# A change to a kernel

A Trainium2 kernel in Tile. Each change is traced through the code before it is run; then its result is given, and at the end why.

## The inputs

From the reference program:

~~~python
D_MODEL = 1024
BATCH = 1
SEQ = 512
DEPTH = 1
N_META = 16
POOL_WIDTH = D_MODEL // 2
POOL_WINDOWS = (2, 4, 8, 16)
POOL_GROUP = POOL_WIDTH // len(POOL_WINDOWS)
N_HEADS = 8
HEAD_DIM = 64
ATTN_WIDTH = N_HEADS * HEAD_DIM
Q_BLOCK = 128
RMS_EPS = 1e-6
IN_SIZES = (POOL_WIDTH, POOL_WIDTH, ATTN_WIDTH, ATTN_WIDTH, ATTN_WIDTH, ATTN_WIDTH, N_HEADS, D_MODEL, D_MODEL)
N_IN = 2 * POOL_WIDTH + 4 * ATTN_WIDTH + N_HEADS + 2 * D_MODEL
CHUNK = 64
TOKEN_BLOCK = 128
EPS = 1e-6
SB_HEADS = 8
SB_HEAD_DIM = 64
SB_WIDTH = SB_HEADS * SB_HEAD_DIM
MLA_HEADS = 8
MLA_NOPE_DIM = 64
MLA_ROPE_DIM = 32
MLA_QK_DIM = MLA_NOPE_DIM + MLA_ROPE_DIM
MLA_V_DIM = 64
MLA_Q_RANK = 384
MLA_KV_RANK = 256
MLA_WIDTH = MLA_HEADS * MLA_V_DIM
ROPE_THETA = 10000.0
MIX_WIDTH = SB_WIDTH + MLA_WIDTH
IN_SPLITS = (SB_WIDTH, 2 * SB_WIDTH, 3 * SB_WIDTH,
             3 * SB_WIDTH + MLA_Q_RANK,
             3 * SB_WIDTH + MLA_Q_RANK + MLA_KV_RANK)
PEER_HEADS = 8
PEER_N_KEYS = 128
def setup_inputs(seed=0):
    out = dict(first_inputs(seed))
    for name, value in second_inputs(seed + 1).items():
        if name != "x":
            out[name + "_2"] = value
    return out
def setup_inputs(seed=0):
    import zlib
    import numpy as np
    out = dict(_drawn_inputs(seed))
    spreads = {}
    factors = {'norm_g': 5.179,
     'attn_norm_2': 2.85,
     'cq_norm_2': 5.763,
     'ckv_norm_2': 3.749,
     'q_norm_2': 5.486,
     'k_norm_2': 6.265,
     'sb_out_norm_2': 5.436,
     'mla_out_norm_2': 5.411,
     'ffn_norm_2': 8.0,
     'peer_w_q_2': 5.318,
     'peer_sub_keys_2': 5.292,
     'peer_u_2': 5.856,
     'peer_v_2': 5.298}
    for name, (base, spread) in spreads.items():
        noise = np.random.default_rng([zlib.crc32(name.encode()), seed]).standard_normal(out[name].shape)
        drawn = base * np.exp(spread * noise) if base else spread * noise
        out[name] = __import__('jax').numpy.asarray(drawn.astype(out[name].dtype))
    for name, factor in factors.items():
        out[name] = (out[name] * factor).astype(out[name].dtype)
    return out
~~~

## The kernel

This version passes the check below. Parts that the changes do not touch are left out, as marked.

~~~python
import math
from contextlib import ExitStack
import numpy as np
import concourse.bass as bass
import concourse.tile as tile
from concourse import mybir
from concourse._compat import with_exitstack
F32 = mybir.dt.float32
F32R = mybir.dt.float32r
BF16 = mybir.dt.bfloat16
I32 = mybir.dt.int32
F16 = mybir.dt.float16
# ... lines 13 to 16 left out
PSUM = bass.MemoryType.PSUM
T = 512
TT = 4
D = 1024
KD = 8
NM = 16
H = 8
# ... lines 24 to 27 left out
INV_FREQ = [float(np.float32(1.0) / np.float32(10000.0 ** (j * 2.0 / 32.0))) for j in range(16)]
# ... lines 29 to 39 left out
def run_all(*gens):
    gens = [g for g in gens if g is not None]
    while gens:
        for g in list(gens):
            try:
                next(g)
            except StopIteration:
                gens.remove(g)
def drain(g):
    for _ in g:
        pass
@with_exitstack
def hybrid_mla_peer_kernel(ctx: ExitStack, tc: tile.TileContext, x, meta, gains, rows, bforget, wf, w1v, w1u, poolw,
                           wup, wout, pos, w2v, w2u, wcq, wckv, wuq, wukv, wo, wpq, skT, uT, peer_u, peer_v, out, stop=None):
    nc = tc.nc
# ... lines 55 to 62 stand in the diff
    ctx.enter_context(tc.manual_schedule())
    def bank(tag, bufs):
        return ps.tile([128, 512], F32, name=tag, tag=tag, bufs=bufs)
    def mm_bank():
        return bank("mm", 2)
    ident = glob.tile([128, 128], F32, name="ident")
    gain = glob.tile([128, NGAIN], F32, name="gain")
    mhalf = glob.tile([128, 8], F32, name="mhalf")
    bf_t = glob.tile([8, 1], F32, name="bf_t")
    xres = px.tile([128, TT, D], F32, name="xres", tag="xres")
    pA = ctx.enter_context(tc.tile_pool(name="pA", bufs=1))
    strmB = ctx.enter_context(ExitStack())
    pB = strmB.enter_context(tc.tile_pool(name="pB", bufs=1))
# ... lines 76 to 79 left out
    G.memset(ident, 1.0)
    G.affine_select(ident, ident, pattern=[[1, 128]], compare_op=OP.is_equal, fill=0.0, base=0, channel_multiplier=-1)
    G.memset(mhalf, -0.5)
    identb, mask_c, mask_s, mask_k = [pB.tile([128, 128], BF16, name=n) for n in ("identb", "mask_c", "mask_s", "mask_k")]
    junkb = pB.tile([128, D], BF16, name="junkb")
    stream = []
    for arr, n in ((w1v, 4), (w1u, 16), (wup, 4), (wout, 4), (w2v, 2), (w2u, 4), (wcq, 2), (wckv, 2), (wuq, 2), (wukv, 1),
                   (wo, 4), (wpq, 8)):
        for i in range(n):
            stream.append(arr[i])
# ... lines 90 to 100 left out
    def split_next():
        i = st["split"]
        if i < len(stream):
            r, n = raws.pop(i)
            hi = strm.tile([128, 2048], F32R, name="whi", tag="whi")
            lo = strm.tile([128, 2048], F32R, name="wlo", tag="wlo")
            S.activation(hi[:, :n], r[:, :n], AF.Copy)
# ... lines 108 to 110 left out
    def unit(k, n):
        i = st["use"]
        st["use"] += 1
        while st["split"] <= i:
            split_next()
            load_next()
        hi, lo = splits.pop(i)
        pat = "p (k n) -> p k n"
        return (hi[:, :k * n].rearrange(pat, k=k), lo[:, :k * n].rearrange(pat, k=k))
    def ahead():
        if st["split"] <= st["use"]:
            split_next()
            load_next()
    def mm3(o, L, R, start, stop):
        PE.matmul(o, L[0], R[0], start=start, stop=False)
        PE.matmul(o, L[0], R[1], start=False, stop=False)
        PE.matmul(o, L[1], R[0], start=False, stop=stop)
    def split_evac(hi, lo, src):
        S.activation(hi, src, AF.Copy)
        V.tensor_tensor(lo, src, hi.bitcast(F32), op=OP.subtract)
    def row_of(dst, name, eng=None):
        o, w = ROWS[name]
        (eng or nc.scalar).dma_start(dst, rows[:, o:o + w].to_broadcast([dst.shape[0], w]))
# ... lines 134 to 139 left out
    def col_of(pool, src, n, p=128):
        ss = small.tile([128, 1], F32, name="ss", tag="ss")
        S.activation(junkb[:p, :n], src, AF.Square, accum_out=ss[:p])
        return rstd_from_ss(ss[:p], n, p)
    def sel_of(pair, k, sl):
        return (pair[0][:, k, sl], pair[1][:, k, sl])
    def tok(tt):
        return slice(tt * 128, (tt + 1) * 128)
    def t_tile(u, m, rhs, nk, n=512, o=None):
        o = mm_bank() if o is None else o
        for k in range(nk):
            mm3(o[:, :n], sel_of(u, k, slice(m * 128, (m + 1) * 128)), rhs(k), k == 0, k == nk - 1)
        return o
    def mm_group(o, lhs, u, nk, k0=0, total=None):
        total = nk if total is None else total
        for k in range(nk):
            mm3(o, lhs(k0 + k), (u[0][:, k, :], u[1][:, k, :]), k0 + k == 0, k0 + k == total - 1)
    def tr_tile(src, cols, name="mm", bufs=2):
        b = bank(name, bufs)
        for i, c in enumerate(cols):
            PE.transpose(b[:, tok(i)], src[:, c * 128:(c + 1) * 128], ident)
        return b
    def tail(out_tile, a, b, c, tr, ev, after):
        ahead()
# ... lines 164 to 171 left out
    def weave(main, fill, rate):
        due = 0.0
        for _ in main:
            due += rate
            while due >= 1.0:
                next(fill, None)
                due -= 1.0
        for _ in fill:
            pass
# ... lines 181 to 198 left out
    with ExitStack() as c1:
# ... lines 200 to 287 left out
        V.tensor_tensor(wf2[1], wf_t, wf2[0].bitcast(F32), op=OP.subtract)
# ... lines 289 to 302 left out
        hx = lambda k: (hT[0][:, k, :], hT[1][:, k, :])
# ... lines 304 to 349 left out
        S.activation(fa, fa, AF.Exp, scale=-1.0)
        S.activation(fa, fa, AF.Ln, bias=1.0)
        V.tensor_scalar(fz, fz, -1.0, 0.0, op0=OP.mult, op1=OP.max)
        V.tensor_tensor_scan(C, fz, fa, 0.0, op0=OP.add, op1=OP.add)
# ... lines 354 to 359 left out
        for uu in range(2):
# ... lines 361 to 374 left out
        for uu in range(2):
# ... lines 376 to 384 left out
        def half_tile(u, m, rhs, o, part, nk=8):
            for k in range(part * nk // 2, (part + 1) * nk // 2):
                mm3(o, sel_of(u, k, slice(m * 128, (m + 1) * 128)), rhs(k), k == 0, k == nk - 1)
        def fill1():
# ... lines 389 to 404 left out
            for g in range(4):
# ... lines 406 to 410 left out
                while w < 2 << g:
                    w2 = t1([128, 528], "ws", bufs=2)
# ... lines 413 to 444 left out
        scs, sums = {}, {}
# ... lines 446 to 449 left out
        def meta_scores():
            for par in range(2):
                mi = mm_bank()
                pr = slice(64 * par, 64 * par + 64)
# ... lines 454 to 458 left out
        def att_a(qt, g):
            n = 128 * (qt + 1)
            sc = tB([128, 4, 528], "sc", tag="sc")
            sm = small.tile([128, 4], F32, name="sum1", tag="sum1")
# ... lines 463 to 467 left out
            for hh in range(4):
                h = 4 * g + hh
                pr = slice(64 * (h % 2), 64 * (h % 2) + 64)
# ... lines 471 to 474 left out
                V.tensor_tensor_reduce(sc[:, hh, n0:16 + n], s[:, :w], cb[:, h, n0:16 + n], -1.0,
                                       mnm[:, h:h + 1] if qt == 3 else big, op0=OP.add, op1=OP.min,
                                       accum_out=mn2[:, hh:hh + 1])
                S.activation(sc[:, hh, 0:16 + n], sc[:, hh, 0:16 + n], AF.Exp, scale=-1.0,
                             bias=mn2[:, hh:hh + 1], accum_out=sm[:, hh:hh + 1])
                yield
        def att_b(qt, g):
            n = 128 * (qt + 1)
            sc, sm = scs.pop((qt, g)), sums.pop((qt, g))
# ... lines 484 to 492 left out
            av = bank("av", 1)
            for hh in range(4):
                pt = bank("pt", 2)
                for j in range(qt + 1):
                    PE.transpose(pt[:, tok(j)], sc[:, hh, 16 + j * 128:16 + (j + 1) * 128], ident)
                pts = t1([128, 512], "pts", bufs=2)
# ... lines 499 to 506 left out
            zs = zz[:, qt, g * 256:(g + 1) * 256].rearrange("p (h d) -> p h d", h=4)
# ... lines 508 to 510 left out
        def attention1():
            steps = [(qt, g) for qt in range(4) for g in range(2)]
            prev = None
            for s in steps + [None]:
# ... lines 515 to 517 left out
                while done < 2:
                    done = 0
                    for gg in (ga, gb):
                        try:
                            next(gg)
# ... lines 523 to 526 left out
        weave(attention1(), fill1(), 0.45)
# ... lines 528 to 533 left out
        for uu in range(4):
            u = unit(8, 256)
            for m in range(2):
                o = t_tile(u, m, hx, 8)
                if m == 0:
                    ahead()
                S.activation(ga_t[:, 2 * uu + m, :], o, AF.Tanh, scale=0.5)
            c = uu
            b = bank("s" if c % 2 else "pt", 2)
            for tt in range(TT):
                PE.transpose(b[:, tok(tt)], zz[:, tt, c * 128:(c + 1) * 128], ident)
# ... lines 545 to 551 left out
        for uu in range(4):
            u = unit(8, 256)
            up = (u[0][:, 0:4, :], u[1][:, 0:4, :])
            ua = (u[0][:, 4:8, :], u[1][:, 4:8, :])
            for m in range(2):
                d = 2 * uu + m
                o2 = t_tile(ua, m, yax, 4, o=bank("pt", 2))
                o = t_tile(up, m, ypx, 4, o=bank("s", 2))
                if m == 0:
                    ahead()
                m1 = t1([128, 512], "th", bufs=2)
                m2 = t1([128, 512], "pts", bufs=2)
# ... lines 564 to 566 left out
                S.activation(mg[0][:, d, :], m1, AF.Copy, scale=0.5)
                V.scalar_tensor_tensor(mg[1][:, d, :], m1, 0.5, mg[0][:, d, :].bitcast(F32), op0=OP.mult, op1=OP.subtract)
        for tt in range(TT):
            nc.scalar.dma_start(xres[:, tt, :], x[tok(tt), :])
        h2 = (tA([128, 8, T], "h2_hi", F32R, tag="qk"), tA([128, 8, T], "h2_lo", F32R, tag="vz"))
        xs = tA([128, TT, D], "xs", tag="cb")
        sv = tB([128, 4, T], "sv", tag="ut")
        rr = glob.tile([128, TT, 2], F32, name="rr")
        ssq = {tt: small.tile([128, 2, 2], F32, name="ssq", tag="ssq") for tt in range(TT)}
        def add_half(tt, n, a):
            d = xres[:, tt, n * 512:(n + 1) * 512]
            V.tensor_tensor(d, d, a, op=OP.add)
            S.activation(junkb[:, :512], d, AF.Square, accum_out=ssq[tt][:, n, 0:1])
            V.tensor_tensor(d, d, frow[:, n * 512:(n + 1) * 512], op=OP.mult)
            S.activation(junkb[:, :512], d, AF.Square, accum_out=ssq[tt][:, n, 1:2])
        uv2 = []
        def last1(one, acc):
# ... lines 584 to 592 left out
            def c_(tt):
                for n in range(2):
                    sl = slice(n * 512, (n + 1) * 512)
                    V.scalar_tensor_tensor(xs[:, tt, sl], xres[:, tt, sl], rr[:, tt, 1:2], n2row[:, sl],
                                           op0=OP.mult, op1=OP.mult)
            def tr_(tt):
                names = (("mm", 2), ("mm", 2)) if tt % 2 == 0 else (("av", 1), ("mi", 1))
                bks[tt] = [tr_tile(xs[:, tt, :], range(4 * kk, 4 * kk + 4), *names[kk]) for kk in range(2)]
            def ev_(tt):
                for kk in range(2):
                    sl = (slice(None), slice(4 * kk, 4 * kk + 4), tok(tt))
                    split_evac(h2[0][sl], h2[1][sl], bks[tt][kk].rearrange("p (k t) -> p k t", k=4))
            vacc = []
            def after(tt):
                if tt == 0:
                    uv2.append(unit(4, 512))
                vacc.append(bank("s" if tt % 2 else "pt", 2))
                mm_group(vacc[tt][:, :], lambda k: sel_of(h2, k, tok(tt)), uv2[0], 4, 0, 8)
                if tt == 1:
                    ahead()
                if tt < 3:
                    return
                u = unit(4, 512)
                for t in range(TT):
                    mm_group(vacc[t][:, :], lambda k: sel_of(h2, k, tok(t)), u, 4, 4, 8)
                    if t == 0:
                        ahead()
                    S.copy(sv[:, t, :], vacc[t])
            tail(one, lambda tt: add_half(tt, 1, acc[tt]), b_, c_, tr_, ev_, after)
        for _ in tok_proj(lambda k, sl: sel_of(mg, k, sl), lambda tt, a: add_half(tt, 0, a), last1):
            pass
        for tt in range(TT):
            S.activation(xres[:, tt, :], xres[:, tt, :], AF.Copy, scale=rr[:, tt, 0:1])
    if stop == 1:
        for tt in range(TT):
            nc.sync.dma_start(out[tok(tt), :], xres[:, tt, :])
        return
    with ExitStack() as c2:
        p2 = c2.enter_context(tc.tile_pool(name="p2", bufs=1))
        def t2(shape, name, dt=F32, tag=None, bufs=None):
            return p2.tile(shape, dt, name=name, tag=tag or name, bufs=bufs)
# ... lines 634 to 647 stand in the diff
        row_of(mrow, "qk")
        crow = t2([128, 640], "crow")
        row_of(crow, "ckv")
        posf = t2([128, TT], "posf")
        V.tensor_copy(posf, posi)
# ... lines 653 to 659 stand in the diff
        cs = t2([128, 2, TT, 16], "cs")
        rn = t2([128, TT, 16], "rn")
        C1, C2 = 6.28125, 0.0019350051879882812
        C3 = 2.0 * math.pi - C1 - C2
        MAGIC = 12582912.0
        for w in range(2):
            d = cs[:, w]
            V.tensor_scalar(rn, ang, 1.0 / (2.0 * math.pi), 0.25 if w == 0 else 0.0, op0=OP.mult, op1=OP.add)
            V.tensor_scalar(rn, rn, MAGIC, MAGIC, op0=OP.add, op1=OP.subtract)
            V.scalar_tensor_tensor(d, rn, -C1, ang, op0=OP.mult, op1=OP.add)
            V.scalar_tensor_tensor(d, rn, -C2, d, op0=OP.mult, op1=OP.add)
            V.scalar_tensor_tensor(d, rn, -C3, d, op0=OP.mult, op1=OP.add)
            if w == 0:
                V.tensor_scalar(d, d, math.pi / 2.0, None, op0=OP.add)
            V.tensor_scalar(d, d, 3.1415925, -3.1415925, op0=OP.min, op1=OP.max)
# ... lines 675 to 681 stand in the diff
        ck2 = t2([128, 2, 2, T], "ck2", F32R, tag="ck")
        krot = t2([128, TT, 32], "krot")
        sspe = t2([128, TT], "sspe")
        mqk = {}
        def rope_ops(dst, src, tt, heads):
            c = cs[:, 0, tt, :].unsqueeze(1).to_broadcast([128, heads, 16])
            s = cs[:, 1, tt, :].unsqueeze(1).to_broadcast([128, heads, 16])
            ra = t2([128, 8, 16], "ra", bufs=2)[:, :heads]
            rb = t2([128, 8, 16], "rb", bufs=2)[:, :heads]
            a, b = src[:, :, 0:16], src[:, :, 16:32]
            G.tensor_tensor(ra, a, c, op=OP.mult)
            G.tensor_tensor(rb, b, s, op=OP.mult)
            ra2 = t2([128, 8, 16], "ra", bufs=2)[:, :heads]
            rb2 = t2([128, 8, 16], "rb", bufs=2)[:, :heads]
            G.tensor_tensor(ra2, a, s, op=OP.mult)
            G.tensor_tensor(rb2, b, c, op=OP.mult)
            G.tensor_tensor(dst[:, :, 0:16], ra, rb, op=OP.subtract)
            G.tensor_tensor(dst[:, :, 16:32], ra2, rb2, op=OP.add)
        def prep():
            cn = {}
            lat = lambda tt: (lambda k: sel_of(h2, k, tok(tt)))
            def cq_tile(us, tt):
                o = mm_bank()
                mm_group(o[:, :384], lat(tt), us[0], 4, 0, 8)
                if tt == 3:
                    ahead()
                yield
                mm_group(o[:, :384], lat(tt), us[1], 4, 4, 8)
# ... lines 710 to 715 left out
            def ck_tile(us, tt):
                o = mm_bank()
                mm_group(o[:, :288], lat(tt), us[0], 4, 0, 8)
                if tt == 3:
                    ahead()
                yield
                mm_group(o[:, :288], lat(tt), us[1], 4, 4, 8)
                S.activation(junkb[:, :32], o[:, 256:288], AF.Square, accum_out=sspe[:, tt:tt + 1])
# ... lines 724 to 730 left out
            def c_T(which, dst, tt):
                src = cn.pop((which, tt))
                nk = src.shape[1] // 128
                b = tr_tile(src, range(nk))
                split_evac(dst[:, 0, :, tok(tt)], dst[:, 1, :, tok(tt)], b[:, :nk * 128].rearrange("p (k t) -> p k t", k=nk))
                yield
            def uq_half(us, tt, n):
# ... lines 738 to 740 left out
                o = mm_bank()
                mm_group(o[:, :384], lambda k: (cq2[:, 0, k, tok(tt)], cq2[:, 1, k, tok(tt)]), us[n], 3)
# ... lines 743 to 750 left out
            def q_norm(tt):
                q = cn["qn", tt]
                ss8 = small.tile([128, 8], F32, name="ss8", tag="ss8")
                V.tensor_reduce(ss8, cn.pop(("ss", tt)), axis=AX.X, op=OP.add)
# ... lines 755 to 759 left out
            def uk_half(u, tt, n):
# ... lines 761 to 763 left out
                o = mm_bank()
                for k in range(2):
                    mm3(o, (ck2[:, 0, k, tok(tt)], ck2[:, 1, k, tok(tt)]), sel_of(u, k, slice(n * 512, (n + 1) * 512)),
# ... lines 767 to 772 left out
                V.tensor_copy(mv[:, tt, n * 256:(n + 1) * 256].rearrange("p (h d) -> p h d", h=4), ov[:, :, 64:128])
# ... lines 774 to 776 left out
            def k_norm(tt):
                kn = cn["kn", tt]
                ss8 = small.tile([128, 8], F32, name="ss8", tag="ss8")
                V.tensor_reduce(ss8, cn.pop(("ss", tt))[:, :, 0:64], axis=AX.X, op=OP.add)
# ... lines 781 to 787 left out
            def heads_T(which, tt, hg):
                if which not in mqk:
                    mqk[which] = tA([96, 8, T], "m" + which, tag="qk" if which == "qn" else "vz")
                src, dst = cn[which, tt], mqk[which]
                b = mm_bank()
                for hh in range(4):
                    PE.transpose(b[:96, tok(hh)], src[:, 4 * hg + hh, :], ident)
                bv = b[:96, :].rearrange("p (h t) -> p h t", h=4)
                (S.copy if hg else V.tensor_copy)(dst[:, 4 * hg:4 * hg + 4, tok(tt)], bv)
                yield
            us = [unit(4, 384), unit(4, 384)]
            lo_eng["e"] = G
            for tt in range(TT):
                yield from cq_tile(us, tt)
            us = [unit(4, 288), unit(4, 288)]
            for tt in range(TT):
                yield from c_T("q", cq2, tt)
            for tt in range(TT):
                yield from ck_tile(us, tt)
            us = [unit(3, 384), unit(3, 384)]
            for tt in range(TT):
                yield from c_T("k", ck2, tt)
            yield from uq_half(us, 0, 0)
            yield from uq_half(us, 0, 1)
            for tt in range(1, TT):
                if tt == 3:
                    yield from heads_T("qn", 0, 0)
                    yield from heads_T("qn", 0, 1)
                nq = q_norm(tt - 1)
                next(nq)
                yield from uq_half(us, tt, 0)
                if tt == 3:
                    lo_eng["e"] = V
                    ahead()
                yield from nq
                yield from uq_half(us, tt, 1)
            u = unit(2, 1024)
            nq = q_norm(3)
            next(nq)
            yield from heads_T("qn", 1, 0)
            yield from heads_T("qn", 1, 1)
            yield from nq
            yield from heads_T("qn", 2, 0)
            yield from heads_T("qn", 2, 1)
            yield from uk_half(u, 0, 0)
            yield from uk_half(u, 0, 1)
            nk = k_norm(0)
            next(nk)
            yield from heads_T("qn", 3, 0)
            yield from uk_half(u, 1, 0)
            yield from nk
            yield from heads_T("qn", 3, 1)
            yield from uk_half(u, 1, 1)
            for tt in (1, 2, 3):
                nk = k_norm(tt)
                next(nk)
                yield from heads_T("kn", tt - 1, 0)
                if tt < 3:
                    yield from uk_half(u, tt + 1, 0)
                yield from nk
                yield from heads_T("kn", tt - 1, 1)
                if tt < 3:
                    yield from uk_half(u, tt + 1, 1)
                if tt == 2:
                    ahead()
            yield from heads_T("kn", 3, 0)
            yield from heads_T("kn", 3, 1)
        def z_bank(i):
# ... lines 856 to 902 stand in the diff
                    V.tensor_scalar(ms[i][:, :w], zs[i][:, :w], 0.0, None, op0=OP.max)
                    S.activation(es[i][:, :w], es[i][:, :w], AF.Exp, scale=-1.0)
# ... lines 905 to 936 stand in the diff
        row_of(mix, "mix")
        row_of(frow2, "ffn")
        mxs = (tB([128, 4, T], "mxs_hi", F32R, tag="sc"), tB([128, 4, T], "mxs_lo", F32R, tag="sc"))
        mxm = (tB([128, 4, T], "mxm_hi", F32R, tag="ut"), t2([128, 4, T], "mxm_lo", F32R, tag="cq"))
        todo = []
        keep = {}
        def o_norm(src, key, half, dst, tt):
            def n0():
                keep[key] = col_of(p2, src, T)
            def n1():
                V.scalar_tensor_tensor(src, src, keep.pop(key), mix[:, half * 512:(half + 1) * 512], op0=OP.mult, op1=OP.mult)
            def n2():
                b = tr_tile(src, range(4), "mi", 1)
# ... lines 950 to 992 stand in the diff
                        V.reciprocal(rs, sm[qt])
                        V.tensor_tensor(ml.rearrange("p (h d) -> p h d", h=8), av.rearrange("p (h d) -> p h d", h=8),
                                        rs.unsqueeze(2).to_broadcast([128, 8, 64]), op=OP.mult)
                        todo.extend(o_norm(ml, ("m", qt), 1, mxm, qt))
                yield
        for qt in range(TT):
            todo.extend(o_norm(sso[:, qt, :], ("s", qt), 0, mxs, qt))
        cnt = 0
        for _ in ml_attention():
            cnt += 1
            if todo and cnt % 2 == 0:
                todo.pop(0)()
        while len(todo) > 1:
            todo.pop(0)()
# ... lines 1007 to 1011 left out
        def add_half2(tt, n, a):
            d = xres[:, tt, n * 512:(n + 1) * 512]
            V.tensor_tensor(d, d, a, op=OP.add)
            S.activation(junkb[:, :512], d, AF.Square, accum_out=ssf[tt][:, n:n + 1])
        def last2(one, acc):
# ... lines 1017 to 1021 left out
            def c_(tt):
                for n in range(2):
                    sl = slice(n * 512, (n + 1) * 512)
                    V.scalar_tensor_tensor(xt3[:, tt, sl], xres[:, tt, sl], rsf[tt], frow2[:, sl], op0=OP.mult, op1=OP.mult)
            def tr_(tt):
                names = (("mm", 2), ("mm", 2)) if tt % 2 == 0 else (("av", 1), ("mi", 1))
                bks[tt] = [tr_tile(xt3[:, tt, :], range(4 * kk, 4 * kk + 4), *names[kk]) for kk in range(2)]
            def ev_(tt):
                for kk in range(2):
                    sl = (slice(None), slice(4 * kk, 4 * kk + 4), tok(tt))
                    split_evac(h3[0][sl], h3[1][sl], bks[tt][kk].rearrange("p (k t) -> p k t", k=4))
            def after(tt):
                if tt == 1:
                    st["q0"] = unit(8, 256)
                    qbanks.extend([bank("s", 2), bank("pt", 2)])
                for m in {1: (0,), 2: (1,), 3: (0, 1)}.get(tt, ()):
                    sl = slice(256, 512) if tt == 3 else slice(0, 256)
                    for k in range(KD):
                        mm3(qbanks[m][:, sl], sel_of(st["q0"], k, slice(m * 128, (m + 1) * 128)), sel_of(h3, k, sl),
                            k == 0, k == KD - 1)
            tail(one, lambda tt: add_half2(tt, 1, acc[tt]), b_, c_, tr_, ev_, after)
            lo_eng["e"] = G
            ahead()
        qbanks = []
        mxl = lambda k, sl: sel_of(mxs, k, sl) if k < 4 else sel_of(mxm, k - 4, sl)
        for _ in tok_proj(mxl, lambda tt, a: add_half2(tt, 0, a), last2):
            todo.pop(0)()
    strmB.close()
    if stop == 2:
        for tt in range(TT):
            nc.sync.dma_start(out[tok(tt), :], xres[:, tt, :])
# ... lines 1053 to 1055 left out
    pP = ctx.enter_context(tc.tile_pool(name="pP", bufs=1))
# ... lines 1057 to 1073 left out
    for s in range(128):
        if s + 1 < 128:
            order.append(("v", s + 1))
        if NAHEAD <= s + NX + 1 < 128:
            order.append(("u", s + NX + 1))
# ... lines 1079 to 1081 left out
    def raw_load():
        if so["i"] < len(order):
            kind, j = order[so["i"]]
            r = rfree.pop(0)
            nc.sync.dma_start(r, uT[j] if kind == "u" else vrows[j])
            raw2.append((kind, j, r))
# ... lines 1088 to 1090 left out
    def prep_half(kind, j, n):
        if n == 0:
            k2, j2, r = raw2.pop(0)
# ... lines 1094 to 1099 left out
        src = r[:, n * 512:(n + 1) * 512]
        S.activation(hi, src, AF.Copy)
        (G if kind == "u" or j < NAHEAD - 1 else V).tensor_tensor(lo, src, hi.bitcast(F32), op=OP.subtract)
# ... lines 1103 to 1120 left out
    hx = lambda k: (h3[0][:, k, :], h3[1][:, k, :])
# ... lines 1122 to 1145 left out
    def route(h, banks):
# ... lines 1147 to 1173 left out
        row = tR([128, TT, 16, 2], "row", F16, bufs=1)
        col = tR([128, TT, 16, 2], "col", F16, bufs=1)
# ... lines 1176 to 1179 left out
        for nm, dst, code, table, w in (("a", Ia, row, t0, 18), ("b", Ja, col, t1_, 16)):
            e = tR([128, TT, 16, w], "oh" + nm, F16, bufs=1)
            work.append((nm, dst, code, table, w, e))
        for nm, dst, code, table, w, e in work:
# ... lines 1184 to 1188 left out
        for nm, dst, code, table, w, e in work:
            V.tensor_tensor(e, e, table.unsqueeze(2).to_broadcast([128, TT, 16, w]), op=OP.mult)
        e2s = []
        for nm, dst, code, table, w, e in work:
# ... lines 1193 to 1197 left out
        for (nm, dst, code, table, w, e), e2 in zip(work, e2s):
# ... lines 1199 to 1201 left out
        for (nm, dst, code, table, w, e), e3 in zip(work, e3s):
# ... lines 1203 to 1242 left out
    sm = tR([128, TT, 8], "psm")
    V.tensor_reduce(sm, gg, axis=AX.X, op=OP.add)
    V.reciprocal(sm, sm)
    V.tensor_tensor(gg, gg, sm.unsqueeze(3).to_broadcast([128, TT, 8, 16]), op=OP.mult)
# ... lines 1247 to 1252 left out
        for n, src in enumerate((Ia, Ja, gg)):
# ... lines 1254 to 1307 left out
    gi = {"load": 0, "use": 0}
# ... lines 1309 to 1335 left out
    ob = [bank("s", 2), bank("s", 2), bank("pt", 2), bank("pt", 2), bank("av", 1), bank("mi", 1)]
    def w_stage(j, gl):
        V.tensor_tensor(gl, gl, gslot(j), op=OP.mult)
        hi = tV([128, ND], "w_hi", F32R, bufs=2)
        lo = tV([128, ND], "w_lo", F32R, bufs=2)
        S.activation(hi, gl, AF.Copy)
        V.tensor_tensor(lo, gl, hi.bitcast(F32), op=OP.subtract)
        return hi, lo
    def v_half(j, n, w):
        hv = vw.pop((j, n))
        for tt in range(3):
            mm3(ob[2 * tt + n], (w[0][:, tok(tt)], w[1][:, tok(tt)]), hv, j == 0, j == 127)
# ... lines 1348 to 1351 left out
    for j in range(9 + NR, NAHEAD):
        run_ahead(j)
        while nb < ND // NB and nb * (NAHEAD - 10 - NR) <= (j - 8 - NR) * (ND // NB):
            pend.append(build(0, nb))
            nb += 1
            if len(pend) > 1:
                build_mm(pend.pop(0))
# ... lines 1359 to 1368 left out
    w = w_stage(0, gl.pop(0))
    for s in range(128):
# ... lines 1371 to 1373 left out
        def other(n):
            if gi["use"] < int(gdue):
                gather_step()
            if todo and s >= begin[todo[0][0]]:
                p, b = todo[0]
                if b * span <= (s - begin[p] + 1) * (ND // NB):
                    nxt.append(build(p, b))
                    todo.pop(0)
# ... lines 1382 to 1394 left out
        w2 = w_stage(s + 1, gl.pop(s + 1)) if s + 1 < 128 else None
# ... lines 1396 to 1398 left out
        if gi["use"] < int(gdue):
# ... lines 1400 to 1403 left out
        w = w2
        jobs = nxt
    assert not todo and not jobs
    while gi["use"] < len(items):
# ... lines 1408 to 1415 left out
def _units(w, n):
    k, c = w.shape
    return np.ascontiguousarray(w.reshape(k // 128, 128, c // n, n).transpose(2, 1, 0, 3).reshape(c // n, 128, -1))
def _chunks(w, n, kc):
    k, c = w.shape
    a = w.reshape(k // (128 * kc), kc, 128, c // n, n).transpose(3, 0, 2, 1, 4)
    return np.ascontiguousarray(a.reshape(-1, 128, kc * n))
def _cols(v):
    return np.asarray(v).reshape(-1, 128).T
def lay_out(i):
    i = {k: np.asarray(v) for k, v in i.items()}
    w1 = i["w_in"][0]
    w1v = np.concatenate([w1[:, 2048:2560], w1[:, 2560:3072]], axis=1)
    w1u = np.concatenate([w1[:, 1024:2048], w1[:, 0:1024], w1[:, 3080:5128]], axis=1)
    up, ua = i["w_up_pool"][0], i["w_up_attn"][0]
    w2 = i["w_in_2"][0]
    gains = _cols(i["pool_scale"])
    rows = np.concatenate([i[n].reshape(1, -1) for n in ("norm_g", "final_norm_g", "attn_norm_2", "ffn_norm_2", "cq_norm_2",
                                                         "ckv_norm_2", "q_norm_2", "k_norm_2", "sb_out_norm_2",
                                                         "mla_out_norm_2")], axis=1)
    return {
        "x": i["x"][0],
        "meta": i["meta_tokens"],
        "gains": np.ascontiguousarray(gains),
        "rows": np.ascontiguousarray(rows),
        "bforget": np.ascontiguousarray(i["b_forget"].reshape(8, 1)),
        "wf": np.ascontiguousarray(i["w_in"][0][:, 3072:3080].reshape(8, 128, 8).transpose(1, 0, 2)),
        "w1v": _chunks(w1v, 512, 4),
        "w1u": _units(w1u, 256),
        "poolw": np.ascontiguousarray(i["pool_w"][0].transpose(1, 0, 2)),
        "wup": np.concatenate([_units(up, 256), _units(ua, 256)], axis=2),
# ... lines 1447 to 1453 stand in the diff
        "wukv": _units(i["w_ukv_2"][0], 1024),
        "wo": _chunks(i["w_o_2"][0], 512, 4),
        "wpq": _units(i["peer_w_q_2"][0], 256),
        "skT": np.ascontiguousarray(i["peer_sub_keys_2"][0].transpose(3, 1, 0, 2).reshape(128, 16, 128)),
        "uT": np.ascontiguousarray(i["peer_u_2"][0].reshape(128, 128, 8, 128).transpose(1, 3, 2, 0).reshape(128, 128, 1024)),
        "peer_u": i["peer_u_2"][0],
        "peer_v": i["peer_v_2"][0],
    }
def kernel(**inputs):
    import concourse.bacc as _bacc
    from concourse.bass_utils import run_bass_kernel_spmd as _run
    nc = _bacc.Bacc("TRN2", target_bir_lowering=False, num_devices=1)
    arrays, args = {}, []
    for name, a in lay_out(inputs).items():
        a = np.ascontiguousarray(a)
        arrays[f"in_{name}"] = a
        args.append(nc.dram_tensor(f"in_{name}", a.shape, mybir.dt.from_np(a.dtype), kind="ExternalInput").ap())
    args.append(nc.dram_tensor("out_0", (T, D), F32, kind="ExternalOutput").ap())
# ... lines 1472 to 1475 left out
~~~

## The check

Each version is built for the chip and then run in the instruction-level simulator with its race detector on. The run must end, and the outputs must be finite and agree with the reference within bounds. A version can fail by a data race, a semaphore race, a deadlock, NaN or inf, wrong values, a read of memory that it has not written, or a refusal by the build. The simulator fills memory that was never written with NaN and refuses most reads of bytes that still belong to an earlier tile. Tile gives a tile its slot at its first write; tiles of one tag take their slots in the order in which the code first writes them, while other ready work may be reordered; a deadlock over slots is found when the kernel is built.

## Change 1, to the kernel above

~~~diff
--- before.py
+++ after.py
@@ -55,8 +55,8 @@
     V, S, G, PE = nc.vector, nc.scalar, nc.gpsimd, nc.tensor
     glob = ctx.enter_context(tc.tile_pool(name="glob", bufs=1))
     scr = ctx.enter_context(tc.tile_pool(name="scr", bufs=1, space=bass.MemoryType.DRAM))
+    px = ctx.enter_context(tc.tile_pool(name="px", bufs=1, side="right"))
     strm_stack = ctx.enter_context(ExitStack())
-    px = ctx.enter_context(tc.tile_pool(name="px", bufs=1, side="right"))
     strm = strm_stack.enter_context(tc.tile_pool(name="strm", bufs=2, side="right"))
     small = ctx.enter_context(tc.tile_pool(name="small", bufs=4))
     ps = ctx.enter_context(tc.tile_pool(name="ps", bufs=1, space=PSUM))
@@ -634,14 +634,14 @@
         hx = lambda k: (h2[0][:, k, :], h2[1][:, k, :])
         sq = tB([128, 4, T], "sq", tag="sc")
         sk = tB([128, 4, T], "sk", tag="sc")
-        def sqk(dst, scl):
-            for uu in range(2):
-                u = unit(8, 256)
-                for m in range(2):
-                    o = t_tile(u, m, hx, 8)
-                    if m == 0:
-                        ahead()
-                    S.activation(dst[:, 2 * uu + m, :], o, AF.Copy, scale=scl)
+        def sqk_half(dst, scl, us, m, part, live):
+            if part == 0:
+                live["o"] = mm_bank()
+            o = live["o"]
+            for k in range(4 * part, 4 * part + 4):
+                mm3(o, sel_of(us, k, slice((m % 2) * 128, (m % 2 + 1) * 128)), hx(k), k == 0, k == KD - 1)
+            if part == 1:
+                S.activation(dst[:, m, :], o, AF.Copy, scale=scl)
         posi = t2([128, TT], "posi", I32)
         nc.scalar.dma_start(posi, pos)
         mrow = t2([128, 192], "mrow")
@@ -653,7 +653,10 @@
         invf = t2([128, 16], "invf")
         for j in range(16):
             G.memset(invf[:, j:j + 1], INV_FREQ[j])
-        sqk(sq, 0.125)
+        usq, usk = unit(8, 256), unit(8, 256)
+        live = {}
+        for part in range(2):
+            sqk_half(sq, 0.125, usq, 0, part, live)
         ang = t2([128, TT, 16], "ang")
         V.tensor_tensor(ang, posf.unsqueeze(2).to_broadcast([128, TT, 16]),
                         invf.unsqueeze(1).to_broadcast([128, TT, 16]), op=OP.mult)
@@ -675,7 +678,29 @@
             S.activation(d, d, AF.Sin)
         V.tensor_scalar(mrow[:, 0:96], mrow[:, 0:96], 96.0 ** -0.5, None, op0=OP.mult)
         S.preload_act_table_set("natural_log_exp_and_others")
-        sqk(sk, 1.0)
+        for part in range(2):
+            sqk_half(sk, 1.0, usk, 0, part, live)
+        ready = {0}
+        def heads_qk():
+            uq_, uk_ = usq, usk
+            for m in range(1, 4):
+                if m == 2:
+                    uq_ = unit(8, 256)
+                for part in range(2):
+                    sqk_half(sq, 0.125, uq_, m, part, live)
+                    if part == 1 and m == 1:
+                        ahead()
+                    yield
+                if m == 2:
+                    uk_ = unit(8, 256)
+                for part in range(2):
+                    sqk_half(sk, 1.0, uk_, m, part, live)
+                    if part == 1:
+                        ready.add(m)
+                        if m == 1:
+                            ahead()
+                    yield
+            ahead()
         so_ = tA([128, 2, TT, T], "so", tag="cb")
         sso, mv = so_[:, 0], so_[:, 1]
         cq2 = t2([128, 2, 3, T], "cq2", F32R, tag="cq")
@@ -856,47 +881,47 @@
             return bank("mi", 1) if i % 3 == 2 else bank("s", 2)
         def z_bank4(i):
             return (mm_bank if i % 2 else lambda: bank("s", 2))()
-        def a_T(i, f, qt, heads, pts):
-            n = 128 * (qt + 1)
+        def segs(step):
+            c, r_ = 0, []
+            for h, qt in step:
+                n = 128 * (qt + 1)
+                r_.append((h, qt, c, n))
+                c += n
+            return r_, c
+        def a_T(i, f, step, pts):
+            sg, w = segs(step)
             pt = bank("pt", 2)
-            for gi in range(len(heads)):
-                for j in range(qt + 1):
-                    c = gi * n + j * 128
-                    PE.transpose(pt[:, c:c + 128], f[:, c:c + 128], ident)
-            w = len(heads) * n
+            for c in range(0, w, 128):
+                PE.transpose(pt[:, c:c + 128], f[:, c:c + 128], ident)
             pts[i] = t2([128, 512], "pts", bufs=2)
             (S.copy if i % 2 else V.tensor_copy)(pts[i][:, :w], pt[:, :w])
-        def a_V(i, qt, heads, pts, src, avs):
-            n = 128 * (qt + 1)
-            if qt not in avs:
-                avs[qt] = bank("av", 1)
-            for gi, h in enumerate(heads):
+        def a_V(i, step, pts, src, av, col):
+            for h, qt, c, n in segs(step)[0]:
                 for j in range(qt + 1):
-                    c = gi * n + j * 128
-                    PE.matmul(avs[qt][:, h * 64:(h + 1) * 64], pts[i][:, c:c + 128], src[:, j, h * 64:(h + 1) * 64],
-                              start=(j == 0), stop=(j == qt))
+                    PE.matmul(av[:, col(h, qt):col(h, qt) + 64], pts[i][:, c + j * 128:c + (j + 1) * 128],
+                              src[:, j, h * 64:(h + 1) * 64], start=(j == 0), stop=(j == qt))
             pts.pop(i)
-        def sb_attention():
-            steps = [(0, (0, 2, 4, 6)), (0, (1, 3, 5, 7)), (1, (0, 2)), (1, (4, 6)), (1, (1, 3)), (1, (5, 7))]
-            steps += [(qt, (h,)) for qt in (2, 3) for h in range(H)]
+        def sb_attention(fill):
+            steps = []
+            for m in range(4):
+                a, b = 2 * m, 2 * m + 1
+                steps += [((a, 0), (a, 2)), ((b, 0), (b, 2)), ((a, 1),), ((b, 1),), ((a, 3),), ((b, 3),)]
             n_ = len(steps)
             zs, es, ms, fs, pts, avs = {}, {}, {}, {}, {}, {}
             def scores(i):
-                qt, heads = steps[i]
-                n = 128 * (qt + 1)
+                while i // 6 not in ready:
+                    next(fill)
                 z = zs[i] = z_bank(i)
-                for gi, h in enumerate(heads):
+                for h, qt, c, n in segs(steps[i])[0]:
                     pr = slice(64 * (h % 2), 64 * (h % 2) + 64)
-                    PE.matmul(z[:, gi * n:(gi + 1) * n], sq[pr, h // 2, tok(qt)], sk[pr, h // 2, 0:n], start=True, stop=False)
-                    PE.matmul(z[:, (gi + 1) * n - 128:(gi + 1) * n], identb, mask_s, start=False, stop=True)
-            def left(i):
-                return len(steps[i][1]) * 128 * (steps[i][0] + 1)
+                    PE.matmul(z[:, c:c + n], sq[pr, h // 2, tok(qt)], sk[pr, h // 2, 0:n], start=True, stop=False)
+                    PE.matmul(z[:, c + n - 128:c + n], identb, mask_s, start=False, stop=True)
             scores(0)
             for i in range(n_ + 3):
                 if i + 1 < n_:
                     scores(i + 1)
                 if i < n_:
-                    w = left(i)
+                    w = segs(steps[i])[1]
                     es[i] = t2([128, 512], "sbe", bufs=2)
                     ms[i] = t2([128, 512], "sbm", bufs=2)
                     S.activation(es[i][:, :w], zs[i][:, :w], AF.Abs)
@@ -905,32 +930,35 @@
                 yield
                 if 0 <= i - 1 < n_:
                     p = i - 1
-                    qt, heads = steps[p]
-                    n, w = 128 * (qt + 1), left(p)
+                    sg, w = segs(steps[p])
                     f = fs[p] = t2([128, 512], "sbf", bufs=3)
-                    for gi in range(len(heads)):
-                        rv_ = slice((gi + 1) * n - 1, gi * n - 1 if gi else None, -1)
+                    for h, qt, c, n in sg:
+                        rv_ = slice(c + n - 1, c - 1 if c else None, -1)
                         V.tensor_tensor_scan(f[:, rv_], ms[p][:, rv_], es[p][:, rv_], 0.0, op0=OP.add, op1=OP.add)
                     V.tensor_tensor(f[:, :w], zs[p][:, :w], f[:, :w], op=OP.subtract)
                     zs.pop(p), es.pop(p), ms.pop(p)
                 if i < n_:
-                    S.activation(es[i][:, :w_of(i)], es[i][:, :w_of(i)], AF.Ln, bias=1.0)
+                    w = segs(steps[i])[1]
+                    S.activation(es[i][:, :w], es[i][:, :w], AF.Ln, bias=1.0)
                 if 0 <= i - 2 < n_:
-                    a_T(i - 2, fs.pop(i - 2), *steps[i - 2], pts)
+                    a_T(i - 2, fs.pop(i - 2), steps[i - 2], pts)
                 yield
                 if 0 <= i - 1 < n_:
-                    w = left(i - 1)
+                    w = segs(steps[i - 1])[1]
                     S.activation(fs[i - 1][:, :w], fs[i - 1][:, :w], AF.Exp)
                 if 0 <= i - 3 < n_:
-                    qt, heads = steps[i - 3]
-                    a_V(i - 3, qt, heads, pts, sv, avs)
-                    if i - 3 == n_ - 1 or steps[i - 2][0] != qt:
-                        V.tensor_copy(sso[:, qt, :], avs.pop(qt))
-                yield
-        def w_of(i):
-            qt = 0 if i < 2 else 1 if i < 6 else 2 if i < 14 else 3
-            return 384 if qt == 2 else 512
-        weave(sb_attention(), prep(), 1)
+                    m = (i - 3) // 6
+                    if m not in avs:
+                        avs[m] = bank("av", 1)
+                    a_V(i - 3, steps[i - 3], pts, sv, avs[m], lambda h, qt: qt * 128 + (h % 2) * 64)
+                    if (i - 3) % 6 == 5:
+                        V.tensor_copy(sso[:, :, m * 128:(m + 1) * 128], avs.pop(m).rearrange("p (t d) -> p t d", t=4))
+                yield
+        def fill2():
+            yield from heads_qk()
+            yield from prep()
+        fill = fill2()
+        weave(sb_attention(fill), fill, 1.1)
         mqT, mkT = mqk["qn"], mqk["kn"]
         rows2 = t2([128, 2, D], "rows2", tag="ck")
         mix, frow2 = rows2[:, 0, :], rows2[:, 1, :]
@@ -950,43 +978,47 @@
                 split_evac(dst[0][:, :, tok(tt)], dst[1][:, :, tok(tt)], b.rearrange("p (k t) -> p k t", k=4))
             return [n0, n1, n2]
         def ml_attention():
-            steps = [(0, (0, 1, 2, 3)), (0, (4, 5, 6, 7)), (1, (0, 1)), (1, (2, 3)), (1, (4, 5)), (1, (6, 7))]
-            steps += [(qt, (h,)) for qt in (2, 3) for h in range(H)]
+            steps = []
+            for g in range(2):
+                steps.append(tuple((h, 0) for h in range(4 * g, 4 * g + 4)))
+            for g in range(4):
+                steps.append(((2 * g, 1), (2 * g + 1, 1)))
+            steps += [((h, qt),) for qt in (2, 3) for h in range(H)]
             n_ = len(steps)
             zs, fs, pts, avs, sm = {}, {}, {}, {}, {}
             def scores(i):
-                qt, heads = steps[i]
-                n = 128 * (qt + 1)
                 z = zs[i] = z_bank4(i)
-                for gi, h in enumerate(heads):
-                    PE.matmul(z[:, gi * n:(gi + 1) * n], mqT[:, h, tok(qt)], mkT[:, h, 0:n], start=True, stop=False)
-                    PE.matmul(z[:, (gi + 1) * n - 128:(gi + 1) * n], identb, mask_k, start=False, stop=True)
+                for h, qt, c, n in segs(steps[i])[0]:
+                    PE.matmul(z[:, c:c + n], mqT[:, h, tok(qt)], mkT[:, h, 0:n], start=True, stop=False)
+                    PE.matmul(z[:, c + n - 128:c + n], identb, mask_k, start=False, stop=True)
             for i in range(3):
                 scores(i)
             for i in range(n_ + 2):
                 if i + 3 < n_:
                     scores(i + 3)
                 if i < n_:
-                    qt, heads = steps[i]
-                    n, w, nh = 128 * (qt + 1), w_of(i), len(heads)
+                    sg, w = segs(steps[i])
+                    nh, qt = len(sg), sg[0][1]
                     if qt not in sm:
                         sm[qt] = small.tile([128, 8], F32, name="sm8", tag="sm8")
                     nm = small.tile([128, 4], F32, name="nm", tag="nm")
                     V.tensor_reduce(nm[:, :nh], zs[i][:, :w].rearrange("p (h n) -> p h n", h=nh), axis=AX.X, op=OP.max,
                                     negate=True)
                     f = fs[i] = t2([128, 512], "sbf", bufs=3)
-                    for gi, h in enumerate(heads):
-                        S.activation(f[:, gi * n:(gi + 1) * n], zs[i][:, gi * n:(gi + 1) * n], AF.Exp,
-                                     bias=nm[:, gi:gi + 1], accum_out=sm[qt][:, h:h + 1])
+                    for gi, (h, qt, c, n) in enumerate(sg):
+                        S.activation(f[:, c:c + n], zs[i][:, c:c + n], AF.Exp, bias=nm[:, gi:gi + 1],
+                                     accum_out=sm[qt][:, h:h + 1])
                     zs.pop(i)
                 yield
                 if 0 <= i - 1 < n_:
-                    a_T(i - 1, fs.pop(i - 1), *steps[i - 1], pts)
+                    a_T(i - 1, fs.pop(i - 1), steps[i - 1], pts)
                 yield
                 if 0 <= i - 2 < n_:
-                    qt, heads = steps[i - 2]
-                    a_V(i - 2, qt, heads, pts, mv, avs)
-                    if i - 2 == n_ - 1 or steps[i - 1][0] != qt:
+                    qt = steps[i - 2][0][1]
+                    if qt not in avs:
+                        avs[qt] = bank("av", 1)
+                    a_V(i - 2, steps[i - 2], pts, mv, avs[qt], lambda h, qt: h * 64)
+                    if i - 2 == n_ - 1 or steps[i - 1][0][1] != qt:
                         av = avs.pop(qt)
                         rs = small.tile([128, 8], F32, name="rs8", tag="rs8")
                         ml = t2([128, 512], "mlo", tag="sbe", bufs=2)
@@ -1447,7 +1479,7 @@
         "wout": _chunks(i["w_out"][0], 512, 4),
         "pos": np.ascontiguousarray(i["positions_2"].reshape(4, 128).T),
         "w2v": _chunks(w2[:, 1024:1536], 512, 4),
-        "w2u": _units(w2[:, 0:1024], 256),
+        "w2u": _units(np.concatenate([w2[:, 0:256], w2[:, 512:768], w2[:, 256:512], w2[:, 768:1024]], axis=1), 256),
         "wcq": _chunks(w2[:, 1536:1920], 384, 4),
         "wckv": _chunks(w2[:, 1920:2208], 288, 4),
         "wuq": _units(i["w_uq_2"][0], 384),
~~~

### Trace

1. Hunks in order.
- H1: `px` is entered before `strm_stack`, so the exit order changes.
- H2: `sqk` becomes `sqk_half`. It fills one "mm" bank in two halves of 4 k-steps and evacuates into `dst[:, m, :]` (`sq`, `sk`, tag "sc").
- H3: `usq, usk = unit(...), unit(...)` (tags "whi"/"wlo", `strm` bufs=2), then sq m=0.
- H4: sk m=0, plus the generator `heads_qk` for m=1..3 and the set `ready`.
- H5: `segs`, new `a_T`/`a_V`, and stick-breaking steps ordered by head pair, with a gate on `ready`.
- H6: scan slices, "av" bank per pair, `sso` copy, `fill2`, rate 1.1.
- H7: `ml_attention` rewritten on `segs`.
- H8: `w2u` column order.

2. H1. Before, an exit of `ctx` with `strm` still open (as at `stop == 1`) closed `px` first and then `strm_stack` closed `strm`. Now `strm` closes before `px`, the reverse of creation. Creation order is px, strm in both versions, so no address moves.

3. H8 against the units. The four units are q[0:256], k[0:256], q[256:512], k[256:512]. They are taken as `usq`, `usk`, `uq_` at m=2, `uk_` at m=2. Slice `(m % 2) * 128` gives m=0,1 from the first pair and m=2,3 from the second, so chunk m holds heads 2m, 2m+1, as before.

4. Slots of whi/wlo (2 each). Call the units A, B, C, D, then wcq0 = E and wcq1 = F.
- `ahead` splits only if `split <= use`. After `usq, usk`, use=2 and split=2, counting from A.
- m=1, sq part 1: `ahead()` splits C, which takes A's slot. A's last readers, the sq m=1 matmuls, are already written.
- m=1, sk part 1: split=3 > use=2, so `ahead()` does nothing.
- m=2: `unit` returns C (use=3). Then `uk_ = unit` splits D, which takes B's slot. B's last reader is sk m=1, already written.
- Final `ahead()`: split=4, use=4, so E is split into C's slot, after sq m=3.
- `prep`: the second `unit(4, 384)` splits F into D's slot, after sk m=3.
- At the start, B needs the slot of the unit before A, a `w2v` unit whose readers lie in phase 1.
Every allocation follows the readers of the tile it replaces, so no slot cycle forms. `load_next` is left out.

5. The "mm" bank across a yield. `live["o"]` is held from part 0 to part 1. Does another "mm" tile come between? `sb_attention` uses `z_bank` ("mi", "s"), "pt" and "av" only. `prep` starts after `heads_qk` ends. The open accumulation group therefore has its bank alone, with `start` at k=0 and `stop` at k=7.

6. Does a score read sq/sk before it is written? Steps 6m..6m+5 use heads 2m, 2m+1, so `h // 2` = m = `i // 6`.
- `ready.add(m)` follows the sk evacuation of m, and the sq evacuation of m came earlier.
- `while i // 6 not in ready: next(fill)` closes the gap. `next(fill)` is called from inside the main generator while `fill` is suspended, which is legal.
- `heads_qk` has 12 yields. `scores(6)` comes at trip i=5, after 15 main yields and about 16 fill steps, so all of it is already drained.
- `sq` and `sk` are first written in the order sq, sk, and both were live together before.

7. Score banks. Step ((a,0),(a,2)) gives segments c=0,n=128 and c=128,n=384, so w=512. Step (a,1) has w=256 and step (a,3) has w=512.
- The second segment's `start=True` clears the bank's bits after the first group (score plus mask) is finished. The Trainium skill, "PSUM — Partial Sum Buffer", states that such a matmul clears bits and not data, so columns 0:128 survive.
- The mask lands at c+n-128 = 0, then 384, on columns just set by the score matmul.
- Both segments of one bank share `pr`, since they have the same head.
- The same page warns that writes from different row tiles of one tiling mode must not meet in one bank × quadrant at the same time. Rows 0:64 and rows 64:128 fall in different steps and so in different z tiles. The full-row mask matmul takes all 128 rows, another tiling mode than the 64 rows of its own score.

8. `z_bank` rotation. "mi" serves i=2,5,... and "s" serves 0,1,3,4,... At trip i=2, `scores(3)` needs z0's slot. z0's last reader, the subtract with p=0, was written at trip 1. `scores(4)` at trip 3 needs z1, released at trip 2. `scores(5)` at trip 4 needs z2, released at trip 3. The pattern is independent of the step contents.

9. Elementwise widths.
- Abs, max, Exp and Ln all use `[:, :w]`. For w=256 only written columns are read.
- Scan with c=0,n=128: `slice(127, None, -1)`. With c=128,n=384: `slice(511, 127, -1)`, columns 511..128. Each segment starts from 0.0.
- `a_T` transposes w/128 blocks and copies `[:w]`.
- Removing `w_of` is harmless. Its qt=2 value of 384 is reproduced by `segs`, and both of its uses are replaced.

10. The "av" bank per pair. `col = qt*128 + (h%2)*64`.
- For m: (a,0)→0, (a,2)→256, (b,0)→64, (b,2)→320, (a,1)→128, (b,1)→192, (a,3)→384, (b,3)→448. All 512 columns are written once.
- Each group runs j=0..qt contiguously with nothing else on this bank between, so no open group is cleared.
- `pts[:, c + j*128...]` pairs key block j with `sv[:, j, h*64:]`.
- The copy at `(i-3) % 6 == 5` writes `sso[:, t, m*128 + (h%2)*64 + d]`, which is column h*64+d. Shapes [128,4,128] agree. m=0..3 covers all of `sso`.
- The next "av" tile (bufs=1) is first written at the following trip, after that copy.

11. Timing of `prep` against shared tags.
- Main has 27 trips × 3 = 81 yields, about 89 fill steps.
- `so_` (tag "cb") is first written either by the `sso` copy at trip 8 or by the `mv` copy. Either needs only `xs` released, and its readers are in phase 1.
- `mqk["qn"]` (tag "qk") takes the slot of `h2[0]`. Its last readers are now in `heads_qk`, `cq_tile` and `ck_tile`, all earlier in the same `fill2` sequence than `heads_T`. The same holds for "vz" and `h2[1]`.
- `mxs` ("sc") and `mxm` ("ut" and "cq") are written after `weave` ends.
- `prep` printed uses only "mm" banks.

12. ScalarE neighbours. The added evacuations are `AF.Copy` among Abs, Exp and Ln. The Trainium skill, "ScalarE: Activation LUTs", lists copy as present in every set. The PSUM source and fp32 destination are those of the old line.

13. H7.
- Steps reproduce the old list: (h,0)×4, pairs at qt=1, singles at qt=2,3.
- Segments within a step are equal in length, so `rearrange(h=nh)` on `[:w]` is exact: 512/4, 512/2, 384/1, 512/1.
- The inner loop rebinds `qt` to the same value.
- `avs[qt]` is created at the same point as before, with `col = h*64`. The pop condition compares `[0][1]`, the qt of each step.

14. Space. No tile is added and no shape grows.

15. Weighing. No fault follows from the printed lines. The riskiest new accesses are two. The score matmul reading `sk[pr, h // 2, 0:n]` while chunks are still being produced is closed by `while i // 6 not in ready`. The reuse of whi/wlo slots with two units live is closed by placing `ahead()` after sq m=1 part 1. The forecast is a pass.

Verdict before the run: it passes the check (chance of passing: 85 in 100).

### Result

The version passed the check.

## Why change 1 passed

A near version failed with a data race:

~~~text
PsumBankConflict: PSUM bank conflict (core 0): PE WRITE(mi_3230) and the earlier PE WRITE(mi_3230) both use PSUM bank 6, partitions 0-31, and nothing orders them: the earlier instruction is PE instruction #2047 and engine PE is only synchronized with PE instructions through #1998. PSUM collision: two Tensor Engine matmuls from different row tiles (stationary operands at SBUF partitions 0 and 64, tiling mode 64x128) write the same PSUM bank quadrant (partitions 0-127 and 0-127) without ordering. The PE array runs different row tiles of one tiling mode concurrently; on trn2 this is NRT error 1004 (PSUM_COLLISION) at 4 or more fp32 columns per matmul and silently wrong sums at 1-2 columns.
[cut]
~~~

From that version to this one:

~~~diff
--- before.py
+++ after.py
@@ -56,6 +56,6 @@
     glob = ctx.enter_context(tc.tile_pool(name="glob", bufs=1))
     scr = ctx.enter_context(tc.tile_pool(name="scr", bufs=1, space=bass.MemoryType.DRAM))
+    px = ctx.enter_context(tc.tile_pool(name="px", bufs=1, side="right"))
     strm_stack = ctx.enter_context(ExitStack())
-    px = ctx.enter_context(tc.tile_pool(name="px", bufs=1, side="right"))
     strm = strm_stack.enter_context(tc.tile_pool(name="strm", bufs=2, side="right"))
     small = ctx.enter_context(tc.tile_pool(name="small", bufs=4))
@@ -906,9 +906,9 @@
             for m in range(4):
                 a, b = 2 * m, 2 * m + 1
-                steps += [((a, 0), (a, 2)), ((b, 0), (b, 2)), ((a, 1), (b, 1)), ((a, 3),), ((b, 3),)]
+                steps += [((a, 0), (a, 2)), ((b, 0), (b, 2)), ((a, 1),), ((b, 1),), ((a, 3),), ((b, 3),)]
             n_ = len(steps)
             zs, es, ms, fs, pts, avs = {}, {}, {}, {}, {}, {}
             def scores(i):
-                while i // 5 not in ready:
+                while i // 6 not in ready:
                     next(fill)
                 z = zs[i] = z_bank(i)
@@ -948,9 +948,9 @@
                     S.activation(fs[i - 1][:, :w], fs[i - 1][:, :w], AF.Exp)
                 if 0 <= i - 3 < n_:
-                    m = (i - 3) // 5
+                    m = (i - 3) // 6
                     if m not in avs:
                         avs[m] = bank("av", 1)
                     a_V(i - 3, steps[i - 3], pts, sv, avs[m], lambda h, qt: qt * 128 + (h % 2) * 64)
-                    if (i - 3) % 5 == 4:
+                    if (i - 3) % 6 == 5:
                         V.tensor_copy(sso[:, :, m * 128:(m + 1) * 128], avs.pop(m).rearrange("p (t d) -> p t d", t=4))
                 yield
~~~

The change packs several (head, query-block) segments into one score tile `z`, and each score matmul takes its stationary operand from `sq[pr, h // 2, tok(qt)]` with `pr = slice(64 * (h % 2), 64 * (h % 2) + 64)`. An even head starts at partition 0, an odd head at partition 64, so they are different row tiles.

The rule stands in the message and in the Trainium skill, "PSUM — Partial Sum Buffer": two TensorE writes from different row tiles of one tiling mode into one bank × quadrant collide, and queue order does not separate them. The two sources agree.

The near version held the step `((a, 1), (b, 1))`, heads 2m and 2m+1 in one tile at columns 0:256 and 256:512. For m = 0 it is step index 2, which `z_bank` sends to "mi" (`i % 3 == 2`), matching `mi_3230` and the operands "at SBUF partitions 0 and 64". The pair is likely those two score matmuls; the race detector did not count the full-row mask matmul between them as ordering them.

This version writes `((a, 1),), ((b, 1),)`, so every step holds one head and one `pr`. The kernel before the change was protected by same-parity groups such as `(0, 2, 4, 6)`. The strides `i // 6`, `(i - 3) // 6` and `% 6 == 5` follow the six steps per pair. A chip run is not run.

The trace in hindsight. Step 7 decided it: both segments of a tile share `pr`, and the two row halves fall in different z tiles.

Step 9 holds on a recount: 128 + 384 = 512, and both scan slices are right. 

Recounts agree: 24 steps, 27 trips, 81 yields, 12 yields in `heads_qk`, drained before `scores(6)` at trip 5.

Step 4 rested on the left-out `load_next` and on the `w2v` unit's slot, step 11 on left-out parts of `prep`. The result settles both: no slot cycle at the build and no stale read in the simulator.

To carry over. When a change packs several matmul outputs into one bank × quadrant of PSUM, list the start partition of each stationary operand: segments of one tiling mode whose operands start at 0 and at 64 need separate tiles, or a wait or an explicit drain between them, even on disjoint columns.
